# A change to a kernel

A Trainium2 kernel in raw Bass. Each change is traced through the code before it is run; then its result is given, and at the end why.

## The inputs

From the reference program:

~~~python
D_MODEL = 1024
BATCH = 1
SEQ = 256
DEPTH = 2
F32 = jnp.float32
PLE_DIM = 256
EPS = 1e-6
NEG = -1e30
TINY = 1e-30
SSD_W = D_MODEL
SSD_HEAD_DIM = 64
SSD_H = SSD_W // SSD_HEAD_DIM
SSD_G = 2
SSD_HG = SSD_H // SSD_G
SSD_N = 128
SSD_CONV = 5
SSD_XBC = SSD_W + 2 * SSD_G * SSD_N
SSD_CHUNK = 64
HG_W = D_MODEL
HG_HEAD_DIM = 128
HG_H = HG_W // HG_HEAD_DIM
HG_CHUNK = 16
ML_W = D_MODEL
ML_HEAD_DIM = 128
ML_H = ML_W // ML_HEAD_DIM
ML_CHUNK = 64
N_BRANCH = 3
D_FF = 2816
FFN_CONV = 3
IN_SIZES = (SSD_W, SSD_XBC, 2 * SSD_H,
            HG_W, 2 * HG_W, HG_W, HG_W,
            ML_W, ML_W, ML_W, 2 * ML_H, 2 * ML_H, ML_W,
            N_BRANCH * D_MODEL)
N_IN = sum(IN_SIZES)
DEPTH_2 = 1
MIX_WIDTH = D_MODEL
ATTN_WIDTH = MIX_WIDTH // 2
POOL_WIDTH = MIX_WIDTH - ATTN_WIDTH
N_DIFF_HEADS = 4
DIFF_HEAD_DIM = ATTN_WIDTH // (2 * N_DIFF_HEADS)
DIFF_VALUE_DIM = 2 * DIFF_HEAD_DIM
ROT_DIM = DIFF_HEAD_DIM // 4
ROPE_THETA = 500000.0
Q_BLOCK = 128
TOP_K_IN_GROUP = 2
def setup_inputs(seed=0):
    out = dict(first_inputs(seed))
    for name, value in second_inputs(seed + 1).items():
        if name != "x":
            out[name + "_2"] = value
    return out
def setup_inputs(seed=0):
    import zlib
    import numpy as np
    out = dict(_drawn_inputs(seed))
    spreads = {}
    factors = {'ssd_d': 6.849,
     'ssd_norm_g': 3.826,
     'hg_lb_raw': 5.278,
     'hg_norm_g': 6.539,
     'ml_i_bias': 8.0,
     'ml_norm_g': 7.413,
     'norm_ffn_g': 2.998,
     'ffn_conv_b': 3.005,
     'norm1_g_2': 8.0,
     'lambda_q1_2': 8.0,
     'lambda_k1_2': 8.0,
     'lambda_q2_2': 3.501,
     'lambda_k2_2': 8.0,
     'subln_g_2': 8.0,
     'pool_scale_2': 4.29,
     'norm2_g_2': 6.824,
     'b_router_group_2': 8.0,
     'b_router_expert_2': 8.0,
     'final_g_2': 2.957}
    for name, (base, spread) in spreads.items():
        noise = np.random.default_rng([zlib.crc32(name.encode()), seed]).standard_normal(out[name].shape)
        drawn = base * np.exp(spread * noise) if base else spread * noise
        out[name] = jnp.asarray(drawn.astype(out[name].dtype))
    for name, factor in factors.items():
        out[name] = (out[name] * factor).astype(out[name].dtype)
    return out
~~~

## The kernel

This version passes the check below. Parts that the changes do not touch are left out, as marked.

~~~python
from contextlib import ExitStack
import numpy as np
import concourse.bass as bass
from concourse import mybir
F32 = mybir.dt.float32
U32 = mybir.dt.uint32
F32R = mybir.dt.float32r
I32 = mybir.dt.int32
ONE_BITS = 0x3F800000
ALU = mybir.AluOpType
ACT = mybir.ActivationFunctionType
AX_X = mybir.AxisListType.X
P = 128
D = 1024
S = 256
# ... lines 16 to 32 left out
GBANKS = 3
KINDS = (["rows"] + ["z"] * 4 + ["xbc"] * 6 + ["hf"] * 8 + ["hq"] * 4 + ["hi"] * 4 + ["hg"] * 4
         + ["mq"] * 4 + ["mk"] * 4 + ["mv"] * 4 + ["mo"] * 4
         + ["gs", "bs"] * 4 + ["gh"] * 4 + ["gm"] * 4 + ["bh"] * 4 + ["bm"] * 4
         + ["out"] * 4 + ["up"] * 22 + ["down"] * 12 + ["ple"] + ["pleg"] * 4)
OF = {k: KINDS.index(k) for k in dict.fromkeys(KINDS)}
PAIRS1 = 3
ADA1 = len(KINDS)
KINDS = KINDS + ["ada"] * (2 * PAIRS1)
UNITS = len(KINDS)
def unit_order():
    out, bh, o = [], OF["bh"], OF["out"]
    ple = OF["ple"]
    for n in range(ADA1):
        if n != ple:
            out.append(n)
        if n == OF["mv"]:
            out += [ADA1, ADA1 + 1]
        elif n == OF["gh"] + 2:
            out += [ADA1 + 2, ADA1 + 3]
        elif n == bh + 3:
            out += [ADA1 + 4, ADA1 + 5]
        elif n == o + 3:
            out.append(ple)
    return out
ORDER = unit_order()
POS = {n: at for at, n in enumerate(ORDER)}
def bank_uses():
    use, out = 0, {}
    for n in ORDER:
        kind = KINDS[n]
        if kind == "ple":
            out[n] = None
        elif kind == "down":
            out[n] = use
            if (n - OF["down"]) % 3 == 2:
                use += 1
        elif kind == "ada":
            out[n] = use
            if (n - ADA1) % 2:
                use += 1
        else:
            out[n] = use
            use += 1
    return out, use
# ... lines 78 to 84 stand in the diff
assert UNITS % RING == 0 and USES % GBANKS == 0
USES_PER_BANK = USES // GBANKS
PAR = {}
_at = 0
for _name, _n in (("mix_g", 8), ("conv_w", 60), ("conv_b", 12), ("ssd_d", 8), ("ssd_g", 8), ("hg_g", 8),
                  ("ml_g", 8), ("ffn_g", 8), ("fconv_w", 132), ("fconv_b", 44), ("row_b", 1), ("a_log", 1),
                  ("lb_raw", 32), ("lb_mask", 2), ("p", 512)):
    PAR[_name] = _at
    _at += _n
NPAR = _at
CON = {}
_at = 0
for _name, _n in (("ident", 128), ("ones", 128), ("fw", 512), ("bw", 512), ("mf", 256), ("mb", 256),
                  ("small", 160), ("lev", 256), ("quarters", 1)):
    CON[_name] = _at
    _at += _n
NCON = _at
HEADS2, HD2 = 4, 64
GROUPS, PER_GROUP = 4, 8
EXPERTS = GROUPS * PER_GROUP
LAMBDA_INIT = 0.8 - 0.6
ADA_UNITS = 6 * D // UC
PAIRS2 = ADA_UNITS // 2 - DEPTH * PAIRS1
WIN_AT = (2, 3, 6, 7, 10, 13, 14, 15)
WIN_ORDER = (0, 2, 4, 6, 7, 1, 3, 5)
PAIR_AT = (0, 4, 8, 11, 16, 18)
WOUT2 = len(WIN_AT) + 2 * PAIRS2
ROUTER = WOUT2 + 4
MOE = ROUTER + 1
UNITS2 = MOE + EXPERTS * 6
ALL_UNITS = DEPTH * UNITS + UNITS2
PAR2 = {}
_at = 0
for _name, _n in (("c", 8), ("b_ada", 48), ("fin1_g", 8), ("n1_g", 8), ("n2_g", 8), ("fin2_g", 8), ("sub_g", 1),
                  ("pool_s", 4), ("lam", 4), ("w_pool", 512), ("b_route", 36)):
    PAR2[_name] = _at
    _at += _n
NPAR2 = _at
SLOTS = 32
QUARTERS = (0, 32, 64, 96)
CON2 = {}
_at = 0
for _name, _n in (("cos", 256), ("sin", 256), ("rot", 128), ("cnt", 1024), ("iota", SLOTS)):
    CON2[_name] = _at
    _at += _n
# ... lines 130 to 180 left out
    def __init__(self, sem, per_layer, credit=0):
        self.sem, self.per, self.credit = sem, per_layer, credit
    def at(self, lay, n):
        return lay * self.per + (self.credit + n)
class Steps:
    def __init__(self, eng, sem):
        self.eng, self.sem, self.n = eng, sem, 0
# ... lines 188 to 190 left out
    def wait(self, back=0):
        self.eng.wait_ge(self.sem, self.n - back)
def program(nc, stream, par_d, con_d, x_d, par2_d, con2_d, out, upto=None):
    ctx = ExitStack()
    with ctx:
# ... lines 196 to 202 left out
        as_r, at = {}, 0
        for name, first, n in (("hidden_low", 0, 42), ("scan_weights_high", 42, 16), ("weights_and_u_split", 58, 40), ("hidden_and_weights_high", 102, 28)):
            if first > at:
                sb(f"before_{name}", [P, first - at, S])
            as_r[first] = sb(name, [P, n, S], F32R)
            at = first + n
        h = sb("h", [P, KC, S])
        with nc.sbuf_tensor("u", [P, KC, S], F32) as u:
            pass
        u_r = sb("u_r", [P, KC, S], F32R)
        par = sb("par", [P, NPAR])
        con = sb("con", [P, NCON])
        rows = sb("rows", [96, S])
        dtr = sb("dtr", [32, S])
        tok = sb("tok", [P, T, P])
        ctok = sb("ctok", [P, T, 48])
        ntok = sb("ntok", [P, T, 48])
        arow = sb("arow", [16, 2, S])
        mneg = sb("mneg", [8, 2, S])
        etok = sb("etok", [P, T, 2, 8])
        rstd = sb("rstd", [P, 2, 2, S])
        small = sb("small", [P, 256])
        rowt = sb("rowt", [EXPERTS, S])
        mod = sb("mod", [P, 80])
        eps = sb("eps", [P, 1])
        path = sb("path", [P, 1])
        nega = sb("nega", [32, 2])
        lb = sb("lb", [P, 3, 16])
        def chunks(at, n):
            return arena[:, at:at + n, :]
        def chunks_r(at, n):
            first = max(a for a in as_r if a <= at)
            return as_r[first][:, at - first:at - first + n, :]
        def flat_r(at, n):
            return chunks_r(at, n).rearrange("p c s -> p (c s)")
        def flat(at, n):
            return arena[:, at:at + n, :].rearrange("p c s -> p (c s)")
        Z, XBC, XTOK, CB = 0, 8, 20, 28
        SE = (32, 35)
        SW = (38, 40, 16, 18)
        SPREAD, MSPREAD = (66, 68, 70, 72), (24, 26, 28, 30)
        HF, HQ, HV, HG, HK, HVT = 42, 58, 66, 74, 82, 98
        HE = (8, 16)
        HATT, HSMALL = 24, 41
        MQ, MK, MO, MERGED = 106, 114, 66, 122
        MVT, ME, MA, HSUM, GH, GM = 32, (51, 54), (82, 85), 98, 88, 8
# ... lines 249 to 255 stand in the diff
        Q2, K2, V2, U2, V2T, O2, P2 = 0, 4, 8, 12, 16, 20, 24
        PADA, PADB, EA, WA, WAT, RD = 28, 33, (38, 42), (46, 48), (50, 52), 54
        HIDE, SG2, ROW = (0, 4), 8, 12
        MEMBER, ADA, ROPE = RD + 3, (60, 62), 104
        ADA_L = (66, 96, 16)
        UTOK, XE, SGE, HSE, HTE, YE, PK, PKW, WNOW = 0, 8, 12, 14, 16, 18, 20, 21, (22, 23)
        E_AT = {n: 64 + 8 * n for n in range(E_EARLY)} | {n: 24 + 8 * (n - 8) for n in range(8, 11)}
        CON2_AT, PAR2_AT = 114, 121
        banks = [ctx.enter_context(nc.psum_tensor(f"bank{i}", [P, 512], F32)) for i in range(8)]
        G, A = banks[:GBANKS], banks[GBANKS:]
        E4 = G + [A[4]]
        ident = con[:, CON["ident"]:CON["ident"] + P]
        ones = con[:, CON["ones"]:CON["ones"] + P]
        mtmp = arena[0:8, XTOK:XTOK + 6, :].rearrange("p (i d) s -> p i d s", d=2)
        rtmp = arena[0:96, XTOK + 6:XTOK + 8, :]
        v2tok = flat(V2T, 4).rearrange("p (i n) -> p i n", i=T)
        xtok = flat(XTOK, 8).rearrange("p (i n) -> p i n", i=T)
        hvtok = flat(HVT, 8).rearrange("p (i n) -> p i n", i=T)
        hatt = flat(HATT, 8).rearrange("p (i a s) -> p i a s", i=T, a=4)
        mvtok = flat(MVT, 9)[:, 0:T * 8 * 129].rearrange("p (i a e) -> p i a e", i=T, a=8)
        hsum = flat(HSUM, 8).rearrange("p (i a e) -> p i a e", i=T, a=8)
        def high(n):
            if n in SCAN and high_at(n) == HF and n < OF["gh"]:
                return halves_r(HF)
            return flat_r(high_at(n), KC)
        def scan_high_or_low(n, x):
            return x.rearrange("p (d n) -> p d n", d=2) if n in SCAN and high_at(n) == HF and n < OF["gh"] else x
        def high_at(n):
            i = NTH_SPLIT[n]
            if i < len(EARLY):
                return WHI1[(i + 1) % 3]
            i -= len(EARLY)
            if i < len(SCAN):
                return WSCAN[i]
            i -= len(SCAN)
            return WHI2[i % 3] if i < len(MID) else WHI[(i - len(MID)) % 3]
        def high_before(n):
            return [m for m in SPLIT if m < n and high_at(m) == high_at(n)][-1:]
        def halves(at, b):
            return chunks(at, 16).rearrange("p (d h) s -> p d (h s)", d=2)[:, :, 4 * b * S:4 * (b + 1) * S]
        def halves_r(at):
            return chunks_r(at, 16).rearrange("p (d h) s -> p d (h s)", d=2)[:, :, 0:4 * S]
        def scan_u(k, n):
            return chunks_r(HK + k + 4 * (k // 4), n)
        def small_f(b):
# ... lines 301 to 321 left out
        unit_done = signal("unit_done", UNITS)
# ... lines 323 to 428 left out
        def done2(m):
            return unit_done.sem, B2 + m + 1
# ... lines 431 to 438 left out
            k = WIN_AT.index(m)
            return k % 2, UB2 + k // 2
        UB2 = DEPTH * USES_PER_BANK
        PAIR_BANK = ((2, UB2), (2, UB2 + 1), (2, UB2 + 2), (2, UB2 + 3), (0, UB2 + 4), (1, UB2 + 4))
        OUT_BANK = (G[0], G[1], A[0], A[1])
        def win_unit(j):
            return WIN_AT[WIN_ORDER.index(j)]
        def win_kept(j):
            b, before = use2(win_unit(j))
            return freed[b].sem, before + 1
        G2 = (UB2 + 5, UB2 + 5, UB2 + 6)
        def evac(lay, unit):
            k = USE[unit]
            s = freed[k % GBANKS]
            return s.sem, s.at(lay, k // GBANKS + 1)
        def last(kind):
            return OF[kind] + KINDS.count(kind) - 1
        sched = [("norm", 0), ("first_split", 1), ("parts", 0), ("unit", 0), ("lb", 0), ("split", 2), ("rows", 0)]
        for n in range(1, OF["hf"]):
            sched += [("split", n + 2), ("unit", n)]
            if n == 1:
                sched.append(("silu_c", 0))
            if n == 2:
                sched.append(("keep_h", 0))
            if n in (3, 6, 9):
                sched.append((f"rows{n // 3}", 0))
        sched.append(("silu_x", 0))
        for i in range(22):
            k = i - 3
            if i < 18:
                sched.append(("hi", OF["hf"] + i + 2))
            if 0 <= k < SSD_H:
                sched.append(("bc", k))
            if 0 <= k - 1 < SSD_H:
                sched.append(("seg", k - 1))
            if i < 18:
                sched.append(("lo", OF["hf"] + i + 2))
            if i < 20:
                sched.append(("unit", OF["hf"] + i))
            if i == 1:
                sched.append(("xs_turn", 0))
            if i == 2:
                sched.append(("cb", 0))
            if 0 <= k - 2 < SSD_H:
                sched.append(("y", k - 2))
# ... lines 484 to 498 stand in the diff
            if 0 <= k < HSTEPS:
                sched.append(("hgA", k))
            if i == 8:
                sched += [("ada", 0), ("ada_read", 0)]
            elif i == 9:
                sched.append(("ada_cols", 0))
            if k == 1:
                sched.append(("ssd_root", 0))
            if 0 <= k - 1 < HSTEPS:
                sched.append(("hgB", k - 1))
            if k == 3:
                sched.append(("ssd_scale", 0))
            if 0 <= k - 2 < HSTEPS:
                sched.append(("hgC", k - 2))
            if 1 <= k <= 5:
                sched.append(("hclamp_late", k - 1))
            if k == 6:
                sched.append(("hlog", 1))
            if i == 16:
                sched.append(("msig", 0))
            if i in (17, 19, 21):
# ... lines 520 to 528 stand in the diff
                sched.append(("ho", 0))
            if k - 2 == 17:
                sched.append(("ho", 1))
            if k - 3 == 17:
                sched.append(("hnorm", 0))
        sched += [("products", gh), ("split", gh + 1), ("products", gh + 1), ("mlA", 0), ("mlA", 1), ("split", gh + 2), ("read", gh),
                  ("xsplit", (1, range(4))), ("hi", gh + 3), ("read", gh + 1)]
        bh, bm, out_, up = OF["bh"], OF["bm"], OF["out"], OF["up"]
        for i in range(1, 10):
            if i >= 2:
                sched += [("split", MID[i]), ("unit", gh + i)] if i < 8 else [("products", bh + i - 8)]
            if i == 2:
                sched += [("ada", 1), ("ada_read", 1)]
            elif i == 3:
                sched.append(("ada_cols", 1))
            if i == 8:
                sched.append(("mlvar", 0))
            if i == 9:
                sched += [("read", bh), ("split", bh + 2)]
            if 2 <= i < 8:
                sched.append(("mlA", i))
            if 0 <= i - 1 < 8:
                sched.append(("mlB", i - 1))
            if i == 1:
                sched.append(("lo", gh + 3))
            if i == 9:
                sched.append(("mlturn", 0))
            if 0 <= i - 2 < 8:
                sched.append(("mlC", i - 2))
            if i == 6:
                sched += [("mlcentre", 0), ("xsplit", (2, range(4)))]
            elif i == 8:
                sched.append(("mlscale", 0))
        sched += [("hi", bh + 3), ("xhi", (3, range(2))), ("mlcentre", 1), ("mlprime", 0), ("products", bh + 2), ("read", bh + 1),
                  ("mlvar", 1), ("lo", bh + 3), ("mlscale", 1), ("xlo", (3, range(2))), ("products", bh + 3), ("split", bm),
                  ("ada", 2), ("ada_read", 2), ("read", bh + 2), ("mlturn", 1), ("xsplit", (3, range(2, 4))), ("read", bh + 3),
                  ("split", bm + 1)]
        sched += [("split", bm + 2), ("unit", bm), ("ada_cols", 2), ("split", bm + 3), ("unit", bm + 1), ("split", out_), ("unit", bm + 2),
                  ("xsplit", (4, range(3))), ("split", out_ + 1), ("unit", bm + 3), ("xsplit", (4, range(3, 4))), ("split", out_ + 2)]
        sched += [("unit", out_), ("split", out_ + 3), ("unit", out_ + 1), ("square", 0), ("split", up), ("unit", out_ + 2),
                  ("square", 1), ("unit", out_ + 3), ("square", 2), ("square", 3), ("norm", 1), ("parts", 1), ("split", up + 1), ("unit", OF["ple"])]
        for i in range(24):
            if i < 22:
                sched += [("split", up + i + 2), ("unit", up + i)]
            if 1 <= i < 23:
                sched.append(("hid", i - 1))
            if i >= 2:
                sched.append(("hsplit", i - 2))
        down, pleg = OF["down"], OF["pleg"]
        tail = list(range(down, down + 12)) + list(range(pleg, pleg + 4))
        for at, n in enumerate(tail):
# ... lines 580 to 583 left out
            elif n >= pleg:
                sched.append(("ple_add", n - pleg))
                if n > pleg:
                    sched.append(("next_sum", n - pleg - 1))
                sched.append(("next_square", n - pleg))
                if n == pleg + 2:
# ... lines 590 to 594 left out
        if upto and not second:
            cut = [i for i, s in enumerate(sched) if s[0] == upto][-1]
# ... lines 597 to 611 left out
        def _(sp):
# ... lines 613 to 621 left out
            with sp.Fori(1, looped) as i:
                for r in range(RING):
                    sp.wait_ge(unit_done.sem, i * RING + (r - RING + 1))
                    sp.dma_start(ring[:, r, :], stream[i * RING + r]).then_inc(landed[r], 16)
            for n in range(looped * RING, total):
                sp.wait_ge(unit_done.sem, n - RING + 1)
# ... lines 628 to 632 left out
            if second:
                for n in range(E_EARLY, ERING):
                    free = n - E_EARLY + WOUT2 + 1 if n < 8 else ROUTER - 1 if n < 11 else ROUTER
                    sp.wait_ge(unit_done.sem, B2 + free + 1)
                    sp.dma_start(e_slot(n), stream[B2 + MOE + n]).then_inc(e_landed[n], 16)
                with sp.Fori(1, EXPERTS * 6 // ERING) as i:
                    for r in range(ERING):
                        sp.wait_ge(unit_done.sem, i * ERING + (B2 + MOE + r - ERING + 1))
                        sp.dma_start(e_slot(r), stream[i * ERING + (B2 + MOE + r)]).then_inc(e_landed[r], 16)
            if not upto or upto == "dense":
                for n in range(2):
                    sp.wait_ge(y2_fin, 5 + n)
                    sp.dma_start(out[:, n * 4 * S:(n + 1) * 4 * S], flat(4 * n, 4)).then_inc(stored, 16)
                sp.wait_ge(stored, 32)
        @block.gpsimd
        def _(pool):
            pool.dma_start(mod[:, 64:72], par2_d[:, PAR2["c"]:PAR2["c"] + 8]).then_inc(par2_in, 16)
            for lay in range(n_layers):
                if lay:
                    pool.wait_ge(hid_ok.sem, hid_ok.at(lay, 0))
                pool.dma_start(par[:], par_d[lay]).then_inc(par_in, 16)
                pool.wait_ge(rows_fin.sem, rows_fin.at(lay, 1))
                if lay:
                    pool.wait_ge(arg_ok.sem, arg_ok.at(lay, 0))
                    pool.wait_ge(marg.sem, marg.at(lay, 0))
                pool.dma_start(rows_d[0:SSD_H], arow[0:SSD_H].rearrange("p d s -> p (d s)")).then_inc(rows_out, 16)
                pool.dma_start(rows_d[SSD_H:SSD_H + ML_H], mneg[0:ML_H].rearrange("p d s -> p (d s)")).then_inc(rows_out, 16)
                pool.wait_ge(rows_out, 32 * (lay + 1))
                for k in range(SSD_H):
                    if k >= 4:
                        pool.wait_ge(arg_ok.sem, arg_ok.at(lay, k - 3))
                    pool.dma_start(flat(SPREAD[k % 4], 2), rows_d[k:k + 1].broadcast_to([P, 2 * S])).then_inc(bc_in[k % 4], 16)
                pool.wait_ge(hcp.sem, hcp.at(lay, HSTEPS))
                pool.wait_ge(ho_ok.sem, ho_ok.at(lay, 4))
                for k in range(ML_H):
                    if k >= 4:
                        pool.wait_ge(marg.sem, marg.at(lay, k - 3))
                    pool.dma_start(flat(MSPREAD[k % 4], 2), rows_d[SSD_H + k:SSD_H + k + 1].broadcast_to([P, 2 * S]))\
                        .then_inc(bc_in[k % 4], 16)
            if second:
                pool.wait_ge(unit_done.sem, unit_done.at(DEPTH - 1, POS[last("down")] + 1))
                pool.dma_start(flat(CON2_AT, 7)[:, 0:NCON2], con2_d).then_inc(par2_in, 16)
                pool.dma_start(flat(PAR2_AT, 3)[:, 0:NPAR2], par2_d).then_inc(par2_in, 16)
        @block.tensor
        def _(pe):
            RHS = {"bs": Z}
# ... lines 679 to 686 stand in the diff
                if n in NTH_SPLIT:
                    pe.wait_ge(whi_ok.sem, whi_ok.at(lay, NTH_SPLIT[n] + 1))
                else:
                    pe.wait_ge(landed[POS[n] % RING], 16 * (lay * (UNITS // RING) + POS[n] // RING + 1))
                if n == OF[kind] and kind in NEED:
                    need, count = NEED[kind]
                    pe.wait_ge(need.sem, need.at(lay, count))
                slot = ring[:, POS[n] % RING, :]
                if kind == "down" and n < OF["down"] + 3:
                    pe.wait_ge(hlo_ok.sem, hlo_ok.at(lay, (8, 16, 22)[sub]))
                if kind == "ple":
                    pe.wait_ge(ym_fin.sem, ym_fin.at(lay, 4))
                    w = slot.rearrange("p (k m) -> p k m", k=2)
                    pin = par[:, PAR["p"]:PAR["p"] + 512].rearrange("p (k s) -> p k s", k=2)
                    for c in range(KC):
                        for k in range(2):
                            mm = pe.matmul(A[c // 2][:, c % 2 * S:c % 2 * S + S], w[:, k, c * P:(c + 1) * P],
                                           pin[:, k, :], start=(k == 0), stop=(k == 1))
                    mm.then_inc(unit_done.sem, 1)
                    return
                use = USE[n]
                bank = G[use % GBANKS]
                if sub == 0 and kind not in ("hi", "mv") and (lay or use >= GBANKS):
                    f = freed[use % GBANKS]
                    pe.wait_ge(f.sem, f.at(lay, use // GBANKS))
                w = slot.rearrange("p (k m) -> p k m", k=KC)
                x = u if kind not in RHS else chunks(RHS[kind], KC)
                if kind == "rows":
                    w = slot[:, 0:KC * 96].rearrange("p (k m) -> p k m", k=KC)
                    for k in range(KC):
                        pe.wait_ge(u_ready.sem, u_ready.at(lay, k + 1))
                        mm = pe.matmul(bank[0:96, 0:S], w[:, k, 0:96], u[:, k, :], start=(k == 0), stop=(k == KC - 1))
                elif kind == "hi":
                    late = (n - OF["hi"]) % 2
                    whi, wlo = (x.rearrange("p (k m) -> p k m", k=4) for x in (high(n), ring_r[:, POS[n] % RING, :]))
                    uhi, ulo = chunks_r(UHI, KC), chunks_r(ULO1, KC)
                    for i in range(T):
                        use = USE[n - late + i]
                        if not late:
                            pe.wait_ge(freed[use % GBANKS].sem, freed[use % GBANKS].at(lay, use // GBANKS))
                        for part, (xx, wx) in enumerate(((uhi, whi), (ulo, whi), (uhi, wlo))):
                            if part == 2 and i == 0:
                                pe.wait_ge(wlo_ok.sem, wlo_ok.at(lay, NTH_SPLIT[n] + 1))
                            for k in range(4):
                                mm = pe.matmul(G[use % GBANKS][:, :], xx[:, 4 * late + k, i * P:(i + 1) * P], wx[:, k, :],
                                               start=(not late and part == k == 0), stop=(late == 1 and part == 2 and k == 3),
                                               skip_group_check=True)
                elif kind == "mv":
                    late = (n - OF["mv"]) % 2
# ... lines 736 to 743 left out
                elif n in NTH_SPLIT:
                    ks = min(KC, FC - KC * sub) if kind == "down" else KC
                    wlo = ring_r[:, POS[n] % RING, :].rearrange("p (k m) -> p k m", k=KC)
# ... lines 747 to 753 left out
                    if kind == "up":
# ... lines 755 to 757 left out
                    elif kind == "bh":
# ... lines 759 to 762 left out
                    elif kind == "pleg":
                        xhi, xlo = chunks_r(UHI, KC), chunks_r(HLO, KC)
                    elif n in SCAN:
                        yhi = [scan_u(k, 1)[:, 0, :] for k in range(KC)]
                        xhi, xlo = None, u_r
                    elif kind in ("gh", "gm"):
# ... lines 769 to 771 left out
                    first = FIRST.get(n)
                    end = kind != "down" or sub == 2
                    if first is not None:
                        late = LATE.get(n, KC)
                        for k0, k1 in ((0, late), (late, KC)):
                            for part, ww in enumerate((whi, wlo)):
# ... lines 778 to 785 left out
                        pe.wait_ge(ulo_ok.sem, ulo_ok.at(lay, LOWS[n]))
# ... lines 787 to 790 left out
                        mm.then_inc(unit_done.sem, 1)
                        return
                    for c in range(2):
                        for part, xx in enumerate((xhi, xlo)):
# ... lines 795 to 807 left out
                mm.then_inc(unit_done.sem, 1)
            def ada_products(w, m, b):
# ... lines 810 to 814 left out
                mm.then_inc(unit_done.sem, 1)
# ... lines 816 to 834 left out
            def item(kind, k, lay):
                if kind in ("unit", "products"):
                    unit(lay, k)
                elif kind == "ada":
# ... lines 839 to 843 left out
                    for m in range(2):
                        at = POS[ADA1 + 2 * k + m]
# ... lines 846 to 925 left out
                elif kind == "hgB":
# ... lines 927 to 930 left out
                    elif k == 0:
# ... lines 932 to 934 left out
                        pe.wait_ge(*evac(lay, last("hi")))
                        pe.wait_ge(*evac(lay, last("hi") - 1))
# ... lines 937 to 982 left out
                elif kind == "mlB":
                    if k:
                        pe.wait_ge(matt.sem, matt.at(lay, k))
                    else:
                        pe.wait_ge(hrs.sem, hrs.at(lay, 4))
                        pe.wait_ge(ones_ok.sem, ones_ok.at(lay, 1))
                        for n in (last("mv") - 1, last("mv")):
# ... lines 990 to 994 left out
                elif kind == "mlC":
# ... lines 996 to 999 left out
                    for t, d, parts in ((0, 0, ((0, 0),)), (0, 1, ((256, 0), (512, 1))),
                                        (1, 0, ((128, 0), (384, 1))), (1, 1, ((640, 1),))):
                        for n, (at, i) in enumerate(parts):
# ... lines 1003 to 1015 left out
            def gemm2(m, x):
# ... lines 1017 to 1026 left out
                mm.then_inc(unit_done.sem, 1)
# ... lines 1028 to 1099 left out
            def out_products(n, ks, first, last):
# ... lines 1101 to 1108 left out
                for c in range(2):
                    for k in ks:
                        mm = pe.matmul(OUT_BANK[n][:, c * S:(c + 1) * S], w[:, k, c * P:(c + 1) * P], arena[:, O2 + k, :],
                                       start=(first and c == 0 and k == ks[0]), stop=(last and k == ks[-1]), skip_group_check=True)
                if last:
                    mm.then_inc(unit_done.sem, 1)
# ... lines 1115 to 1190 left out
            mm.then_inc(unit_done.sem, 1)
# ... lines 1192 to 1237 left out
            def slot_gate_up(i, c):
# ... lines 1239 to 1244 left out
                for j in range(4):
# ... lines 1246 to 1253 left out
                    mm.then_inc(unit_done.sem, 1)
# ... lines 1255 to 1269 left out
            def slot_down(i, c):
# ... lines 1271 to 1274 left out
                for j in range(2):
# ... lines 1276 to 1283 left out
                    mm.then_inc(unit_done.sem, 1)
# ... lines 1285 to 1325 left out
            def moe_units(first, e_gate, e_down, start):
# ... lines 1327 to 1333 left out
                for j in range(4) if e_gate is not None else ():
# ... lines 1335 to 1343 left out
                    mm.then_inc(unit_done.sem, 1)
# ... lines 1345 to 1349 left out
                for j in range(2):
# ... lines 1351 to 1359 left out
                    mm.then_inc(unit_done.sem, 1)
# ... lines 1361 to 1369 left out
        def _(act):
            st = Steps(act, act_step)
            def unit(lay, n):
                kind, j = KINDS[n], n - OF[KINDS[n]]
                j = j // 2 if kind in ("gs", "bs") else j
                if kind in ("bs", "bh", "bm", "out", "down") or kind in ("hi", "mv") and j % 2 == 0:
                    return
                act.wait_ge(unit_done.sem, unit_done.at(lay, POS[n] + 1))
                if kind == "hi":
# ... lines 1379 to 1383 left out
                if kind == "mv":
# ... lines 1385 to 1398 left out
                elif kind in ("xbc", "up"):
# ... lines 1400 to 1410 left out
                else:
                    dst = {"z": Z, "hf": HF, "hq": HQ, "hg": HG, "mq": MQ, "mk": MK, "mo": MO,
                           "gs": MERGED, "gh": GH, "gm": GM, "pleg": PLG}[kind]
                    func = {"z": ACT.Silu, "gs": ACT.Sigmoid, "gh": ACT.Sigmoid, "gm": ACT.Sigmoid,
                            "pleg": ACT.Sigmoid}.get(kind, ACT.Copy)
                    at = dst + 2 * j
                    if n == OF["gh"] + 1:
                        act.wait_ge(uhi_ok.sem, uhi_ok.at(lay, 12))
                    if kind == "mo" and j == 0:
# ... lines 1420 to 1432 left out
            def ada_item(k, lay):
                n = ADA1 + 2 * k + 1
                ada_read(lay * PAIRS1 + k, USE[n] % GBANKS, (unit_done.sem, unit_done.at(lay, POS[n] + 1)), ADA_L[k])
            def item(kind, k, lay):
# ... lines 1437 to 1472 left out
                elif kind in ("xsplit", "xhi"):
# ... lines 1474 to 1479 left out
                    elif k == 4:
                        act.wait_ge(unit_done.sem, unit_done.at(lay, POS[last("bh")] + 1))
# ... lines 1482 to 1506 left out
                elif kind == "silu_x":
                    act.wait_ge(*evac(lay, last("xbc")))
# ... lines 1509 to 1512 left out
                elif kind == "hsig":
                    if k == 0:
                        act.wait_ge(*evac(lay, last("hg")))
                    act.activation(halves(HK, k), halves(HF, k), ACT.Sigmoid, scale=-1.0)
                    act.activation(halves(HF, k), halves(HF, k), ACT.Sigmoid).then_inc(hsig.sem, 1)
# ... lines 1518 to 1531 left out
                elif kind == "hlog":
                    act.wait_ge(hclamp.sem, hclamp.at(lay, k + 1))
                    act.activation(halves(HF, k), halves(HF, k), ACT.Ln)
                    act.activation(small_f(k), small_f(k), ACT.Ln, scale=1.0 / LN_FLOOR).then_inc(hln.sem, 1)
                elif kind == "hgA":
# ... lines 1537 to 1542 left out
                    act.activation(half(flat(e, 4), m, 1), half(flat(HF + 4 * b, 4), m, 1), ACT.Exp)
                    act.activation(half(flat(e, 4), m, 0), half(flat(HF + 8 + 4 * b, 4), m, 0), ACT.Exp)
# ... lines 1545 to 1560 left out
                elif kind == "msig":
                    act.wait_ge(*evac(lay, last("mo")))
# ... lines 1563 to 1579 left out
                elif kind in ("split", "hi"):
                    i = NTH_SPLIT[k]
                    act.wait_ge(landed[POS[k] % RING], 16 * (lay * (UNITS // RING) + POS[k] // RING + 1))
                    for m in high_before(k):
                        act.wait_ge(unit_done.sem, unit_done.at(lay, POS[m] + 1))
                    if k == OF["gh"]:
                        act.wait_ge(unit_done.sem, unit_done.at(lay, POS[OF["gs"] + 6] + 1))
                    elif k == OF["gh"] + 1:
                        act.wait_ge(unit_done.sem, unit_done.at(lay, POS[OF["bs"] + 6] + 1))
                    elif k == OF["gh"] + 3:
                        act.wait_ge(yh_fin.sem, yh_fin.at(lay, 1))
                    elif k == OF["up"]:
                        act.wait_ge(unit_done.sem, unit_done.at(lay, POS[last("bh")] + 1))
                    act.activation(high(k), scan_high_or_low(k, ring[:, POS[k] % RING, :]), ACT.Copy).then_inc(whi_ok.sem, 1)
# ... lines 1594 to 1602 left out
                elif kind == "hid":
                    act.wait_ge(*evac(lay, OF["up"] + k))
# ... lines 1605 to 1706 left out
            def dense():
# ... lines 1708 to 1710 left out
                with act.Fori(0, EXPERTS - 1) as e:
                    act.wait_ge(unit_done.sem, e * 6 + (B2 + MOE + 8))
# ... lines 1713 to 1718 left out
            def gate(r, c):
                act.wait_ge(unit_done.sem, r * 6 + (B2 + MOE + (6 * c + 2 if c or not isinstance(r, int) else 4)))
# ... lines 1721 to 1723 left out
            def outputs(r, c):
                act.wait_ge(unit_done.sem, r * 6 + (B2 + MOE + (6 * c + 10 if c < EXPERTS - 1 else 6 * EXPERTS)))
# ... lines 1726 to 1753 left out
        def _(dve):
# ... lines 1755 to 1757 left out
            def taps(lay, n, width, wn, chans, dsts):
                bank, f = G[USE[n] % GBANKS], freed[USE[n] % GBANKS]
                offs = [j for j in range(width) if j != width // 2]
                for a, j in enumerate(offs):
                    d = j - width // 2
                    lo, hi = max(0, -d), S - max(0, d)
                    for c in range(2):
                        if a:
                            st.wait(back=1)
                        o = arena[:, dsts[c], lo:hi]
                        ins = stt(o, bank[:, c * S + lo + d:c * S + hi + d], pc(wn, chans[c] * width + j), o,
# ... lines 1769 to 1774 left out
            def unit(lay, n):
                kind, j = KINDS[n], n - OF[KINDS[n]]
                j = j // 2 if kind in ("gs", "bs") else j
                if kind not in ("bs", "bh", "bm", "out", "down", "xbc", "up"):
# ... lines 1779 to 1785 left out
                if kind == "up":
# ... lines 1787 to 1789 left out
                dve.wait_ge(unit_done.sem, unit_done.at(lay, POS[n] + 1))
# ... lines 1791 to 1798 left out
                else:
                    g = {"bh": GH, "bm": GM}[kind] + 2 * j
                    if j == 0:
                        dve.wait_ge(*evac(lay, last("gm")))
# ... lines 1803 to 1806 left out
                    if kind == "bm":
# ... lines 1808 to 1810 left out
            def decay_args(k, lay, e, spread, col, ready):
                w, row = flat(e, 3), flat(spread, 2)
                for i, d, lo, hi, at, mask in ((0, 0, 0, 256, 0, cn("mf", 0, 256)), (0, 1, 0, 128, 256, cn("mb", 128, 256)),
                                               (1, 0, 128, 256, 384, cn("mf", 0, 128)), (1, 1, 0, 256, 512, cn("mb", 0, 256))):
                    ins = stt(w[:, at:at + hi - lo], row[:, d * S + lo:d * S + hi], ntok[:, i, col(d):col(d) + 1], mask,
                              ALU.add, ALU.min)
                ins.then_inc(ready.sem, 1)
            def clamp(h):
                for c in (h, h + 8):
                    ts(arena[:, HK + c, :], arena[:, HK + c, :], lb[:, 1, c:c + 1], None, ALU.mult)
                    ins = ts(arena[:, HF + c, :], arena[:, HF + c, :], lb[:, 1, c:c + 1], lb[:, 0, c:c + 1],
                             ALU.mult, ALU.add)
                st.done(ins)
            def clamp_tails(b):
                st.wait()
                st.done(ts(small_f(b), halves(HF, b), TINY, LN_FLOOR, ALU.max, ALU.min))
                st.wait()
                ts(halves(HF, b), halves(HF, b), LN_FLOOR, None, ALU.max).then_inc(hclamp.sem, 1)
            def item(kind, k, lay):
                if kind in ("unit", "read"):
                    unit(lay, k)
                elif kind == "norm":
                    if k == 0:
                        dve.wait_ge(par_in, 16 * (lay + 1))
                    dve.wait_ge(rs_ready.sem, rs_ready.at(lay, k + 1))
                    x = chunks(PLG, KC) if lay and k == 0 else h
                    for c in range(KC):
                        stt(u[:, c, :], x[:, c, :], pc(("mix_g", "ffn_g")[k], c), rstd[:, 1, 0, :], ALU.mult, ALU.mult)\
                            .then_inc(u_ready.sem, 1)
                elif kind == "parts":
                    for j in range(4):
                        dve.wait_ge(uhi_ok.sem, uhi_ok.at(lay, 24 * k + j + 1))
                        x = u[:, 2 * j:2 * j + 2, :].rearrange("p c s -> p (c s)")
                        low = u_r[:, 2 * j:2 * j + 2, :].rearrange("p c s -> p (c s)") if k else flat_r(ULO1 + 2 * j, 2)
                        ins = tt(low, x, flat_r(UHI + 2 * j, 2).bitcast(F32), ALU.subtract)
                    ins.then_inc(ulo_ok.sem, 1)
                elif kind == "ada_cols":
                    n, b = lay * PAIRS1 + k, USE[ADA1 + 2 * k] % GBANKS
                    dve.wait_ge(ada_mm, n + 1)
                    V.tensor_copy(mod[:, 4 * n:4 * n + 4], G[b][:, 0:4]).then_inc(freed[b].sem, 1)
                elif kind in ("xsplit", "xlo"):
                    k, pieces = k
                    at, hi = ((None, UHI2), (HQ, YHHI), (MO, YMHI), (MERGED, MGHI), (None, UHI))[k - 1]
                    if k == 1:
                        dve.wait_ge(uhi_ok.sem, uhi_ok.at(lay, 12))
                        return
                    for j in pieces:
                        dve.wait_ge(uhi_ok.sem, uhi_ok.at(lay, 4 * (k + 1 + k // 5) + j + 1))
                        if k == 5:
                            x, low = h[:, 2 * j:2 * j + 2, :].rearrange("p c s -> p (c s)"), flat_r(HLO + 2 * j, 2)
                        else:
                            x, low = flat(at + 2 * j, 2), flat_r(at + 2 * j, 2)
                        ins = tt(low, x, flat_r(hi[j] if k == 2 else hi + 2 * j, 2).bitcast(F32), ALU.subtract)
                    if 3 in pieces:
                        ins.then_inc(ulo_ok.sem, 1)
                elif kind == "u_low":
                    dve.wait_ge(unit_done.sem, unit_done.at(lay, POS[last("mv")] + 1))
                    for j in range(4):
                        dve.wait_ge(uhi_ok.sem, uhi_ok.at(lay, 4 + j + 1))
                        x, low = (t[:, 2 * j:2 * j + 2, :].rearrange("p c s -> p (c s)") for t in (u, u_r))
                        ins = tt(low, x, scan_u(2 * j, 2).bitcast(F32).rearrange("p c s -> p (c s)"), ALU.subtract)
                    ins.then_inc(ulo_ok.sem, 1)
                elif kind == "lb":
                    raw = [par[:, PAR["lb_raw"] + 16 * i:PAR["lb_raw"] + 16 * i + 16] for i in range(DEPTH)]
                    st.done(tt(small[:, 0:16], raw[0], raw[1], ALU.max))
                    st.wait()
                    st.done(tt(small[:, 16:32], raw[0], small[:, 0:16], ALU.subtract))
                    st.wait()
                    tt(small[:, 32:48], raw[1], small[:, 0:16], ALU.subtract).then_inc(lb_in.sem, 1)
                    dve.wait_ge(lb_exp.sem, lb_exp.at(lay, 1))
                    st.done(tt(small[:, 80:96], small[:, 48:64], small[:, 64:80], ALU.add))
                    st.wait()
                    st.done(V.reciprocal(small[:, 96:112], small[:, 80:96]))
                    st.wait()
                    st.done(tt(small[:, 112:128], small[:, 48:64], small[:, 96:112], ALU.mult))
                    st.done(tt(small[:, 128:144], small[:, 64:80], small[:, 96:112], ALU.mult))
                    st.wait()
                    st.done(stt(lb[:, 2, :], small[:, 112:128], pc("lb_mask", 0), small[:, 112:128], ALU.mult, ALU.subtract))
                    st.wait()
                    st.done(stt(lb[:, 0, :], small[:, 128:144], pc("lb_mask", 1), lb[:, 2, :], ALU.mult, ALU.add))
                    st.wait()
                    st.done(ts(lb[:, 1, :], lb[:, 0, :], -1.0, 1.0, ALU.mult, ALU.add))
                    dve.wait_ge(nega_exp.sem, nega_exp.at(lay, 1))
                    st.done(ts(nega[:, 1:2], nega[:, 0:1], -1.0, None, ALU.mult))
                elif kind == "rows":
                    dve.wait_ge(*evac(lay, OF["rows"]))
                    stt(rtmp[:, 0, :], rows[:, :], -1.0, rows[:, :], ALU.mult, ALU.max).then_inc(sp_abs.sem, 1)
                    dve.wait_ge(sp_ln.sem, sp_ln.at(lay, 1))
                    st.done(stt(dtr[:, :], rows[0:32, :], 0.0, rtmp[0:32, 0, :], ALU.max, ALU.add))
                    st.wait()
                    st.done(ts(rows[0:32, :], dtr[:, :], nega[:, 1:2], None, ALU.mult))
                    st.wait()
                    stt(rows[64:80, :], rows[64:80, :], 0.0, rtmp[64:80, 0, :], ALU.min, ALU.subtract)\
                        .then_inc(rows_ok.sem, 1)
                elif kind == "rows1":
                    dve.wait_ge(rowsT.sem, rowsT.at(lay, 1))
                    V.tensor_copy(tok[:].rearrange("p i n -> p (i n)"), A[3][:, 0:2 * P]).then_inc(tok_ok.sem, 1)
                elif kind == "rows2":
                    dve.wait_ge(tok_ok.sem, tok_ok.at(lay, 1))
                    dve.wait_ge(cum_ok.sem, cum_ok.at(lay, 1))
                    sums = A[2][:, 0:96].rearrange("p (i n) -> p i n", i=T)
                    st.done(ts(ntok[:, :, 0:32], sums[:, :, 0:32], -1.0, None, ALU.mult))
                    st.done(tt(ntok[:, :, 32:48], tok[:, :, 32:48], sums[:, :, 32:48], ALU.subtract))
                    dve.wait_ge(cum_ok.sem, cum_ok.at(lay, 2))
                    st.done(V.tensor_copy(arow[:].rearrange("p d s -> p (d s)"), A[1][0:16, :]))
# ... lines 1916 to 1996 left out
                elif kind == "hlog":
                    dve.wait_ge(hln.sem, hln.at(lay, k + 1))
                    st.done(tt(halves(HF, k), halves(HF, k), small_f(k), ALU.add))
                    st.wait()
                elif kind == "hgA":
                    b, l = divmod(k, 9)
                    e = HE[k % 2]
                    pf, sbw = flat(HF + 4 * b, 4), flat(HF + 8 + 4 * b, 4)
# ... lines 2005 to 2152 left out
                elif kind in ("split", "lo"):
                    dve.wait_ge(whi_ok.sem, whi_ok.at(lay, NTH_SPLIT[k] + 1))
                    w = ring[:, POS[k] % RING, :]
                    tt(scan_high_or_low(k, ring_r[:, POS[k] % RING, :]), scan_high_or_low(k, w), high(k).bitcast(F32), ALU.subtract)\
# ... lines 2157 to 2165 left out
                elif kind == "ple_add":
                    dve.wait_ge(*evac(lay, OF["pleg"] + k))
# ... lines 2168 to 2216 left out
            W = S + 16
            pa = flat(PADA, 5)[:, 0:4 * W].rearrange("p (g w) -> p g w", g=4)
            pb = flat(PADB, 5)[:, 0:4 * W].rearrange("p (g w) -> p g w", g=4)
            def pool_means():
# ... lines 2221 to 2226 left out
                src, dst, lo = pb, pa, 1
                for g in range(4):
# ... lines 2229 to 2236 left out
                    hi = W - lo if g else W
                    st.done(tt(dst[:, g + 1:4, lo + k:hi - k], src[:, g + 1:4, lo:hi - 2 * k], src[:, g + 1:4, lo + 2 * k:hi], ALU.add))
                    st.wait()
                    src, dst, lo = dst, src, lo + k
# ... lines 2241 to 2417 left out
            def dense():
# ... lines 2419 to 2422 left out
                with dve.Fori(0, (EXPERTS - 2) // 2) as i:
                    for a in range(2):
                        dve.wait_ge(unit_done.sem, (i * 2 + a) * 6 + (B2 + MOE + 10))
# ... lines 2426 to 2508 left out
def layer_units(i, lay, ada):
    sizes = (("z", D), ("xbc", 1536), ("dt", 32), ("hq", D), ("hf", 2 * D), ("hi", D), ("hg", D), ("mq", D), ("mk", D),
             ("mv", D), ("mi", 16), ("mf", 16), ("mo", D), ("gates", 3 * D))
    seg, at = {}, 0
# ... lines 2513 to 2520 left out
    parts = [packed] + [(units_by_token if k in ("hi", "mv") else units)(seg[k])
                             for k in ("z", "xbc", "hf", "hq", "hi", "hg", "mq", "mk", "mv", "mo")]
# ... lines 2523 to 2603 left out
~~~

## The check

Each version is built for the chip and then run in the instruction-level simulator with its race detector on. The run must end, and the outputs must be finite and agree with the reference within bounds. A version can fail by a data race, a semaphore race, a deadlock, NaN or inf, wrong values, a read of memory that it has not written, or a refusal by the build. The simulator fills memory that was never written with NaN and refuses most reads of bytes that still belong to an earlier tile. The race detector takes semaphore waits and drains, with what follows from them, as order. Queue order serves between TensorE's matmuls and transposes, except in the row-tile case below; on another engine it does not order a compute instruction's write after an earlier compute instruction's read, whatever the distance. It also counts as data races, when nothing orders them, two engines on one PSUM bank and 32-partition quadrant, reads included; two matmuls from different row tiles of one tiling mode into one bank and quadrant; and two Pool instructions in which different Q7 cores both read or both write the same 16 partitions, the cores being counted from each operand's start partition. A wait on an engine's compute instruction covers its earlier compute instructions. Most reads of SBUF or PSUM bytes last written under another tensor's name are refused, padding included.

## Change 1, to the kernel above

~~~diff
--- before.py
+++ after.py
@@ -78,7 +78,7 @@
 USE, USES = bank_uses()
 EARLY = [n for n, kind in enumerate(KINDS) if kind in ("z", "xbc", "hf", "hq", "hi", "hg")]
 MID = [n for n, kind in enumerate(KINDS) if kind in ("gh", "gm", "bh", "bm", "out")][2:]
-SCAN = [n for n, kind in enumerate(KINDS) if kind in ("mo", "gs")] + [OF["gh"], OF["gh"] + 1]
+SCAN = [n for n, kind in enumerate(KINDS) if kind == "gs"] + [OF["gh"], OF["gh"] + 1]
 SPLIT = EARLY + SCAN + MID + [n for n, kind in enumerate(KINDS) if kind in ("up", "down", "pleg")]
 SPLITS = len(SPLIT)
 NTH_SPLIT = {n: i for i, n in enumerate(SPLIT)}
@@ -249,7 +249,7 @@
         HID, FT, PLE, PLG = 8, (98, 100), 42, 50
         WHI, UHI, HIDHI = (58, 66, 74), 82, 102
         WHI1, ULO1 = (106, 114, 122), 90
-        WSCAN = (HF, 122, HF, 122, HF, HF, HF, HF, 42, 0)
+        WSCAN = (HF, HF, HF, HF, 42, 0)
         WHI2, UHI2, YHHI, YMHI, MGHI = (42, 74, 0), 16, (114, 116, 118, 96), 24, 114
         HLO = 0
         SQ = 106
@@ -484,15 +484,15 @@
         mq = OF["mq"]
         sched += [("hsig", 0), ("products", mq), ("products", mq + 1), ("ssd_norm", 0), ("hsig", 1), ("read", mq),
                   ("hclamp", 0), ("hsilu", 0), ("read", mq + 1), ("hgK", 0), ("hlog", 0), ("ssd_log", 0)]
-        gh, gs, mo = OF["gh"], OF["gs"], OF["mo"]
+        gh, gs = OF["gh"], OF["gs"]
         for i in range(2, 24):
             if i in (17, 19, 21):
                 sched.append(("hi", gs + i - 15))
             elif i == 23:
                 sched.append(("hi", gh))
-            elif 11 <= i <= 15:
-                sched.append(("hi", mo + i - 11 if i < 15 else gs))
-            if i == 12:
+            elif i == 15:
+                sched.append(("hi", gs))
+            if i == 15:
                 sched.append(("u_low", 0))
             sched.append(("products", mq + i))
             k = i - HG_DELAY
@@ -520,9 +520,9 @@
                 sched.append(("lo", gs + i - 15))
             elif i == 23:
                 sched.append(("lo", gh))
-            elif 11 <= i <= 15:
-                sched.append(("lo", mo + i - 11 if i < 15 else gs))
-            if i == 10:
+            elif i == 15:
+                sched.append(("lo", gs))
+            if i == 14:
                 sched.append(("u_high", 0))
             sched.append(("read", mq + i))
             if k - 2 == 8:
@@ -679,8 +679,8 @@
             NEED = {"bs": (ys_fin, 1)}
             HILO = {"bm": (YMHI, MO), "out": (MGHI, MERGED)}
             LATE = {OF["bm"]: 4, OF["out"]: 6, OF["pleg"]: 6}
-            FIRST = {EARLY[0]: 0, OF["mo"]: 1, MID[0]: 2, OF["bh"]: 3, OF["bm"]: 4, OF["out"]: 5, OF["up"]: 6, OF["pleg"]: 7}
-            LOWS = {EARLY[0]: 1, OF["mo"]: 2, MID[0]: 2, OF["bh"]: 3, OF["bm"]: 4, OF["out"]: 5, OF["up"]: 6, OF["pleg"]: 7}
+            FIRST = {EARLY[0]: 0, OF["gs"]: 1, MID[0]: 2, OF["bh"]: 3, OF["bm"]: 4, OF["out"]: 5, OF["up"]: 6, OF["pleg"]: 7}
+            LOWS = {EARLY[0]: 1, OF["gs"]: 2, MID[0]: 2, OF["bh"]: 3, OF["bm"]: 4, OF["out"]: 5, OF["up"]: 6, OF["pleg"]: 7}
             def unit(lay, n):
                 kind = KINDS[n]
                 sub = (n - OF["down"]) % 3 if kind == "down" else 0
~~~

### Trace

**Step 1. The hunks.**
- `SCAN` loses the four `mo` units. It keeps gs (4), gh and gh+1. `SPLIT`, `SPLITS` and `NTH_SPLIT` shrink by four.
- `WSCAN` goes from ten to six entries: `(HF, HF, HF, HF, 42, 0)`. The high buffer at chunk 122 is no longer used here.
- The first half of the scan schedule drops `hi` for `mo` at i = 11..14, keeps gs at i = 15, and moves `u_low` from i = 12 to i = 15.
- The second half does the same for `lo`, and moves `u_high` from i = 10 to i = 14.
- `FIRST` and `LOWS` have key `OF["gs"]` in place of `OF["mo"]`, with the same values 1 and 2.

**Step 2. Unit numbers.** `KINDS` counts out as rows 0, z 1–4, xbc 5–10, hf 11–18, hq 19–22, hi 23–26, hg 27–30, mq 31–34, mk 35–38, mv 39–42, mo 43–46, gs/bs alternating 47–54, gh 55–58. So `mq + i` gives mo for i = 12..15, the first gs at i = 16, the last bs at i = 23. The loop issues ("products", 46), the last mo unit, at i = 15.

**Step 3. Do the split tables still agree?** EARLY has 4+6+8+4+4+4 = 30 entries. SCAN now has 6: n = 47, 49, 51, 53, 55, 56, at indices 30..35. `WSCAN[i]` with i = 0..5 gives HF four times, then 42 and 0. For gs, `high(n)` takes `halves_r(HF)`. For gh the test `n < OF["gh"]` is false and `flat_r(42, 8)` is used, the same slots gh and gh+1 had before. Schedule order of the `hi` items is gs at 15, then i = 17, 19, 21 with `gs + i - 15` = 49, 51, 53, then gh at 23. That matches `NTH_SPLIT` order, so `whi_ok` and `wlo_ok` counts rise as waited for. The tables close.

**Step 4. gs weights reuse HF half 0.** Does one gs high overwrite another still in use? `high_before(49)` is [47], and ACT waits `unit_done.at(lay, POS[m] + 1)` before writing. In the schedule, hi 49 stands at i = 17, after products 47 at i = 16, so no cycle arises. For the first gs, SCAN holds no earlier HF user. The first write into half 0 comes at i = 15 instead of i = 11, hence later against the scan's own readers. The value of `HG_DELAY` is in left-out lines. Nothing here is pulled earlier.

**Step 5. Which path does mo take now?** In the tensor engine's `unit`, `if n in NTH_SPLIT` is false for 43..46, so it waits on `landed`. Then `x = u if kind not in RHS else ...` applies; of `RHS` the printed entry is `{"bs": Z}`, so x is the full `u`. The `elif n in NTH_SPLIT` branch is skipped, and the final branch, left out, is where `mq` and `mk`, also outside SPLIT, go. So the mo products read `u` as fp32 in all eight chunks. Before the change, mo read `u_r` (lows) and `scan_u` (highs) through the `n in SCAN` branch.

**Step 6. Who else touches those bytes?** The declaration is:
`with nc.sbuf_tensor("u", ...) as u: pass` followed by `u_r = sb("u_r", [P, KC, S], F32R)`.
The first tensor is released at once and the second, the same size, takes its place, so u and u_r share bytes. The in-place form of `u_low` fits this: `x, low = (t[...] for t in (u, u_r))` and `tt(low, x, scan_u(...), ALU.subtract)`. After `u_low`, those bytes hold the low part of u, under the name `u_r`. So every read of u by mo must finish before `u_low` begins.

**Step 7. What does u_low wait for?** Its lines are unchanged:
`dve.wait_ge(unit_done.sem, unit_done.at(lay, POS[last("mv")] + 1))`, where `last("mv")` is 42, and then `uhi_ok` at 4 + j + 1 for each j. The explicit gate covers units through mv, which sufficed when mv was the last reader of full u. Now mo 43..46 are also readers. Does `uhi_ok` carry them?

**Step 8. Transitive order through u_high.** ACT reaches `u_high` at i = 14, just before ("read", 45). ACT's queue has earlier run ("read", 44), which waits `unit_done.at(lay, POS[44] + 1)`. So its `uhi_ok` increments follow mo 43 and 44, and those two are ordered before u_low. Unit 45 is issued at i = 14 before the hg items, whose cross-engine waits may order it before u_low; those lines are largely left out. This leaves unit 46.

**Step 9. Unit 46 at i = 15.** The schedule reads: ("hi", gs), ("u_low", 0), ("products", 46). The vector engine does u_low when 42 is done and u_high has landed. The tensor engine, having left i = 14, takes 46 when `landed` is met and when `freed[use % GBANKS]` shows the bank free, which is an ACT release of an earlier use. Does any of these waits name u_low's end? u_low increments `ulo_ok`, and the only waiter shown for it here is `FIRST`/`LOWS`, keyed on gs, unit 47, after 46. Does u_low wait for 46? Its target is unit 42 and `u_high` comes before 46. Neither direction has an edge.

**Step 10. Could the order be right either way?** If the tensor engine is first, the vector engine overwrites chunks that 46 is still reading, unordered. If the vector engine is first, 46 reads lows, under the name u instead of u_r. No schedule makes mo+3 correct by synchronization. u_low is four subtractions over two chunks each; unit 46 reads all eight chunks per column half, so both touch the same chunks. The engines are independent: the Trainium skill's overview states that they synchronize only through semaphores.

**Step 11. Remaining places.** `u_high` moved later still precedes its readers: u_low at 15 and gs at 16. `FIRST[47] = 1`, `LOWS[47] = 2` keep u_low's `ulo_ok` count. No deadlock appears: u_low's waits are for units and ACT items earlier in the schedule. No space grows.

**Step 12. Weighing.** The certain fault is u_low's write of `u_r` against mo+3's read of `u`, placed one trip too early and gated on mv. It is a read/write pair with no order, so the race detector should report it. The refused read under another name is at most a second possibility. Wrong values would come after either. The forecast is a data race.

Verdict before the run: it fails with a data race (chance of passing: 3 in 100).

### Result

The version failed with a data race.

~~~text
RaceCondition: Single-core race (core 0)
WRITE(u_r) without proper synchronization with prior op READ(u) which is PE instruction #2073, but this WRITE is only synchronized with PE instructions through #2064.
Prior Instruction I-2680 :  PE Matmult out=[dt.float32@bank1_set+256:[[512, 128], [1, 256]]] in=[dt.float32@u_set:[[2048, 128], [1, 256]], dt.float32@ring_set+6272:[[8192, 128], [1, 128]]] start_tensor_calc=True stop_tensor_calc=False tile_size=(128, 128) tile_position=(0, 0) 
Current Instruction I-16870 : DVE TensorTensor wait:S[u_high_ready]>=5 out=[dt.float32r@u_r_set:[[2048, 128], [1, 512]]] in=[dt.float32@u_set:[[2048, 128], [1, 512]], dt.float32@weights_and_u_split_set+6144:[[10240, 128], [1, 512]]] op=AluOpType.subtract 
~~~

## Trying a fix

The race is between the vector engine's `u_low` write of `u_r` and PE read #2073 of `u`; the write is ordered only through #2064. The read uses bank1 at +256 and ring offset 6272, that is slot 3, second column half, k = 0. Unit 45 has position 47, slot 3, and use 46, bank 1, so the message names the mo unit that step 8 left open; unit 46, in step 9, has the same missing edge. Change 1 set this off by taking mo out of `SCAN`: units 43 to 46 now read full `u`, while `u_low` still waits for `last("mv")`. A repair must order all mo reads before the in-place subtraction. The wait itself is the place, since moving the schedule item alone adds no edge.

~~~diff
--- before.py
+++ after.py
@@ -1865,5 +1865,5 @@
                         ins.then_inc(ulo_ok.sem, 1)
                 elif kind == "u_low":
-                    dve.wait_ge(unit_done.sem, unit_done.at(lay, POS[last("mv")] + 1))
+                    dve.wait_ge(unit_done.sem, unit_done.at(lay, POS[last("mo")] + 1))
                     for j in range(4):
                         dve.wait_ge(uhi_ok.sem, uhi_ok.at(lay, 4 + j + 1))
~~~

The wait now covers unit 46 and every earlier PE read, 45 included. Unit 47 then waits for `ulo_ok`, so it takes the low part. A cycle is the new risk: `u_low` stands before products 46 in the schedule, but that unit needs only its landed weights, the bank released by the read of 43, and scan items up to i = 14. Left-out waits around `u_high` and the `FIRST` branch remain the main doubt. Chance of passing: 87 in 100.

The patched version passed the check.

The run confirms the patched gate: the race is gone and no cycle, refused read or wrong value appears; the patched version was not run on a chip. The patch cures the fault and keeps the change whole. It gives up any overlap of `u_low` with the mo products. "Moving the schedule item alone adds no edge" rests on left-out lines: hg waits passed on the way could carry one. The doubt about `u_high` and `FIRST` was a guess at such lines too.

## Why change 1 failed

The rule comes from the message and the Trainium skill's overview page: engines order only through semaphores, and unsynchronized access to the same memory is a real hazard. In the original kernel mo read the split halves, so the gate on mv covered the last reader of the full `u`. A chip could multiply lows in place of `u` (not run).

The trace in hindsight. Steps 6 and 7 decided it: the shared bytes, and a gate still naming unit 42 once mo reads the full `u`. Step 12 says "against mo+3's read of `u`"; the reported read belongs to mo+2, unit 45. Step 8 left unit 45 open because the hg waits "may order it before u_low"; the message settles that they do not. Step 8's order through unit 44 agrees with the message. Unit 46 is likewise unordered by the printed lines, but the message does not name it. Step 5 rested on the left-out final branch; the message confirms a read of `u` with ring weights. The refused read by name in step 12 did not appear in the patched version, whose gate covers all four mo units.

To carry over. When units move back from split operands to a full buffer that another step later overwrites in place, under the same name or a second one, recount the last reader, and check that the overwriting step's own wait, or another wait that it follows, covers that reader.
